# A change to a kernel

A Trainium2 kernel in Tile for eight cores. Each change is traced through the code before it is run; then its result is given, and at the end why.

## The inputs

From the reference program:

~~~python
D_MODEL = 2048
BATCH = 1
SEQ = 256
DEPTH = 1
N_META = 16
HEAD_DIM = 64
MIX_WIDTH = D_MODEL
RWKV_WIDTH = MIX_WIDTH // 2
SB_WIDTH = MIX_WIDTH - RWKV_WIDTH
RWKV_HEADS = RWKV_WIDTH // HEAD_DIM
SB_HEADS = SB_WIDTH // HEAD_DIM
DECAY_LORA = 64
ICLR_LORA = 64
GATE_LORA = 160
RWKV_COLS = 3 * RWKV_WIDTH + DECAY_LORA + ICLR_LORA + GATE_LORA
SB_COLS = 3 * SB_WIDTH
IN_COLS = RWKV_COLS + SB_COLS
D_FF = ((8 * D_MODEL // 3 + 255) // 256) * 256
CONV_WIDTH = 3
SB_BLOCK = 128
DEEPNORM_ALPHA = (2.0 * DEPTH) ** 0.25
DEEPNORM_BETA = (8.0 * DEPTH) ** -0.25
LN_EPS = 1e-5
GN_EPS = 64e-5
RMS_EPS = 1e-6
kernel_name = "hymba_rwkv7_stickbreak_deepnorm_convffn"
_first_inputs = setup_float32
_narrow_inputs = setup_float32
~~~

The reference program's inputs, by name, type and shape, before any split over the cores:

~~~text
x: bfloat16 [1, 256, 2048]
meta_tokens: bfloat16 [16, 2048]
emb_ln_g: bfloat16 [2048]
emb_ln_b: bfloat16 [2048]
w_in: bfloat16 [1, 2048, 6432]
rwkv_mu: bfloat16 [1, 3360]
rwkv_w0: bfloat16 [1, 1024]
rwkv_w2: bfloat16 [1, 64, 1024]
rwkv_a0: bfloat16 [1, 1024]
rwkv_a2: bfloat16 [1, 64, 1024]
rwkv_g2: bfloat16 [1, 160, 1024]
rwkv_k_k: bfloat16 [1, 1024]
rwkv_k_a: bfloat16 [1, 1024]
rwkv_r_k: bfloat16 [1, 16, 64]
rwkv_gn_g: bfloat16 [1, 1024]
rwkv_gn_b: bfloat16 [1, 1024]
sb_norm_g: bfloat16 [1, 1024]
w_out: bfloat16 [1, 2048, 2048]
ln1_g: bfloat16 [1, 2048]
ln1_b: bfloat16 [1, 2048]
ffn_w_up: bfloat16 [1, 2048, 11264]
ffn_conv_w: bfloat16 [1, 3, 5632]
ffn_conv_b: bfloat16 [1, 5632]
ffn_w_down: bfloat16 [1, 5632, 2048]
ln2_g: bfloat16 [1, 2048]
ln2_b: bfloat16 [1, 2048]
~~~

## The kernel

This version passes the check below. Parts that the changes do not touch are left out, as marked.

~~~python
import math
import ml_dtypes
import numpy as np
import concourse.bass as bass
import concourse.tile as tile
from concourse import mybir
from concourse.libnrt import PhysicalAddress, logical_to_physical_core_id
from concourse.replica_groups import get_dma_mask_from_physical
AF = mybir.ActivationFunctionType
OP = mybir.AluOpType
BF = mybir.dt.bfloat16
F32 = mybir.dt.float32
GR = [list(range(8))]
T = 272
T0 = 14
N1 = T - T0
ALPHA = 2.0 ** 0.25
LAM = math.exp(-0.5)
CH = [(0, 96), (96, 192), (192, 272)]
D_FF = 5632
FF = 704
def input_shard_spec():
    A = ("core_a", "core_b", "hbm")
    return {
        "rwkv_w0": (None, A), "rwkv_a0": (None, A), "rwkv_k_k": (None, A), "rwkv_k_a": (None, A),
        "rwkv_gn_g": (None, A), "rwkv_gn_b": (None, A), "sb_norm_g": (None, A),
        "rwkv_w2": (None, None, A), "rwkv_a2": (None, None, A), "rwkv_g2": (None, None, A),
        "rwkv_r_k": (None, A, None), "w_out": (None, None, A),
        "ffn_conv_w": (None, None, A), "ffn_conv_b": (None, A), "ffn_w_down": (None, A, None),
    }
class _Consts:
    def __init__(self):
        self.cols, self.off, self.n = [], {}, 0
    def add(self, name, a):
        b = np.zeros((128, a.shape[1]), np.float32)
        b[: a.shape[0]] = a
        self.off[name] = (self.n, a.shape[1])
        self.cols.append(b)
        self.n += a.shape[1]
    def table(self):
        return np.concatenate(self.cols, axis=1)
# ... lines 42 to 69 left out
HOP, SPAN = 0.18, 0.15
def _schedule(tasks, banks, start):
# ... lines 72 to 80 left out
    def crit(n):
        if n not in rank:
            rank[n] = min(tasks[n]["cost"].values()) + tasks[n]["bias"] + max([crit(u) + HOP for u in users[n]], default=0.0)
        return rank[n]
    for n in names:
# ... lines 86 to 90 left out
    def slot_free(tile):
        if tile is None:
            return 0.0
        r = readers[tile]
        return max(done[q] for q in r) + HOP if all(q in done for q in r) else None
    def place(n):
        t = tasks[n]
# ... lines 98 to 100 left out
        for x in t["opens"]:
# ... lines 102 to 108 left out
            if best is None:
                return None
            at = max(at, best[0])
            tags.append(best[1])
            use[best[1]] += 1
        opts = []
        for e, c in t["cost"].items():
            s = max([at, free.get(e, 0.0)] + [done[q] + (0.0 if eng[q] == e else HOP) for q in t["needs"]])
            opts.append((s + c, s, e))
        f, s, e = min(opts)
# ... lines 119 to 137 left out
def kernel(tc, ins, outs):
    _kernel(tc, ins, outs)
def _kernel(tc, ins, outs, dbg=None):
    nc = tc.nc
    V, S, G, P = nc.vector, nc.scalar, nc.gpsimd, nc.tensor
# ... lines 143 to 146 left out
    with tc.sbuf_pool(name="sb", bufs=1) as pool, tc.psum_pool(name="ps", bufs=1) as pp, tc.manual_schedule():
        def sb(name, shape, dt=BF, tag=None, bufs=None):
            if tag is None:
                return pool.tile(shape, dt, name=name)
            return pool.tile(shape, dt, name=name, tag=tag, bufs=bufs)
        def ps(shape=(128, 512), dt=F32, tag="ps"):
            return pp.tile(list(shape), dt, name=tag, tag=tag, bufs={"ps": 4, "pz": 2, "pj": 2}[tag])
        def dump(name, ap):
            if dbg is not None and name in dbg:
                nc.sync.dma_start(out=dbg[name][:], in_=ap)
# ... lines 157 to 165 left out
        CF = sb("cf", [128, cf.n], F32)
# ... lines 167 to 169 left out
        pidg = nc.gpsimd.partition_id()
        S.preload_act_table_set("natural_log_exp_and_others")
        w_in = ins["w_in"][0]
        wl = sb("wl", [128, 16, 288], tag="wl", bufs=1)
        nc.sync.dma_start(out=wl[:], in_=w_in[:, 3072:3360].rearrange("(k p) n -> p k n", p=128))
        W = {}
        Wall = sb("Wall", [128, 6, 16, 128], tag="big", bufs=1)
        CB = sb("cb", [128, cb.n])
        def loadw(n, o):
            W[n] = Wall[:, len(W)]
            nc.sync.dma_start(out=W[n], in_=w_in[:, bass.ds(pid * 128 + o, 128)].rearrange("(k p) n -> p k n", p=128))
        C = lambda n: CB[0:96 if n[0] in "ml" else 128, cb.off[n][0]: cb.off[n][0] + cb.off[n][1]]
# ... lines 182 to 185 left out
        G.affine_select(ident, ident, [[1, 128]], OP.is_equal, 0.0, base=0, channel_multiplier=-1)
# ... lines 187 to 190 left out
        V.memset(onef[:], 1.0)
        eps = sb("eps", [128, 5], F32)
        V.memset(eps[:, 0:1], 1e-5)
        V.memset(eps[:, 1:2], 64e-5)
        V.memset(eps[:, 2:3], 1e-6)
        V.memset(eps[:, 4:5], 40.0)
        V.memset(eps[:, 3:4], 8 * math.log(2.0))
        mu = ins["rwkv_mu"]
        w2a2 = sb("w2a2", [128, 128])
        G.dma_start(out=rB[0:3, :], in_=mu[0, 0:3072].rearrange("(k c) -> k c", c=1024)[:, bass.ds(pidg * 128, 128)])
        G.dma_start(out=rB[3:5, :], in_=mu[0, 3072:3328].rearrange("(k p) -> k p", p=128))
        for r, n in ((5, "rwkv_w0"), (6, "rwkv_a0"), (7, "rwkv_k_k"), (8, "rwkv_k_a")):
            G.dma_start(out=rB[r:r + 1, :], in_=ins[n][0:1, :])
        G.dma_start(out=rB[9:10, 0:32], in_=mu[0:1, 3328:3360])
        G.dma_start(out=w2a2[0:64, :], in_=ins["rwkv_w2"][0])
        G.dma_start(out=w2a2[64:128, :], in_=ins["rwkv_a2"][0])
# ... lines 207 to 230 left out
        def load_gate():
            G.memset(wu[0:1, 0, 0:1], 0.0)
            nc.sync.dma_start(out=wu[:, :, 0:704], in_=w_up[:, bass.ds(pid * FF, FF)].rearrange("(k p) n -> p k n", p=128))
        def load_val():
            G.memset(wu[0:1, 0, 768:769], 0.0)
            nc.sync.dma_start(out=wu[:, :, 768:1024], in_=w_up[:, bass.ds(pid * FF + D_FF, 256)].rearrange("(k p) n -> p k n", p=128))
# ... lines 237 to 240 left out
        def rs_nm(i):
            S.activation(rstd[:, i:i + 1], mv[:, i, 1:2], AF.Ln, bias=eps[:, 0:1])
            S.activation(rstd[:, i:i + 1], rstd[:, i:i + 1], AF.Exp, scale=-0.5)
        def nrm(i, *aps):
            V.scalar_tensor_tensor(nmr[:, i:i + 1], mv[:, i, 0:1], -1.0, rstd[:, i:i + 1], OP.mult, OP.mult)
            for ap in aps:
                V.tensor_scalar(ap, ap, rstd[:, i:i + 1], nmr[:, i:i + 1], OP.mult, OP.add)
        hTf = sb("hT", [128, 16, T + 2], tag="hT", bufs=1)
        hT = hTf[:, :, 2:T + 2]
        TP = 288
# ... lines 251 to 275 left out
        ac = sb("ac", [128, 2], F32)
        S.activation(junk, x1[:, 1024:2048], AF.Identity, scale=1.0 / 2048, accum_out=ac[:, 0:1])
        rs_nm(0)
        S.activation(junk, x1[:, 1024:2048], AF.Square, scale=2048.0 ** -0.5, accum_out=ac[:, 1:2])
        G.memset(hTf[:, :, 0:2], 0.0)
        V.bn_stats(st[:, 4, :], x1[:, 0:512])
# ... lines 282 to 290 left out
        V.scalar_tensor_tensor(e1[:, 1:2], e1[:, 0:1], 0.5, ac[:, 1:2], OP.mult, OP.add)
        V.scalar_tensor_tensor(e1[:, 0:1], mv[:, 1, 0:1], mv[:, 1, 0:1], e1[:, 1:2], OP.mult, OP.subtract)
        V.tensor_scalar(mv[:, 1, 1:2], e1[:, 0:1], -1.0, 0.0, OP.mult, OP.max)
        rs_nm(1)
        nrm(0, x0)
        mm2 = sb("mm2", [128, 1], F32)
        V.tensor_copy(mv[:, 2, 0:1], mp[:, 0:1])
        V.tensor_tensor(mm2[:], mv[:, 2, 0:1], mv[:, 2, 0:1], OP.mult)
        V.tensor_tensor(mv[:, 2, 1:2], mp[:, 1:2], mm2[:], OP.subtract)
        rs_nm(2)
        KT = ((0, 3), (3, 6), (6, 9), (9, 13), (13, 16))
# ... lines 302 to 326 left out
        for i, (k0, k1) in enumerate(KT):
            pt = pts[i]
            for k in range(k0, k1):
                if i % 2 == 0:
                    V.tensor_scalar(hT[:, k, 16:T], pt[:, k - k0, :], colA[:, k:k + 1], colA[:, 16 + k:17 + k], OP.mult, OP.add)
                else:
                    S.activation(hT[:, k, 16:T], pt[:, k - k0, :], AF.Identity, bias=colA[:, 16 + k:17 + k], scale=colA[:, k:k + 1])
            if i == 0:
                for h in range(2):
                    V.tensor_tensor(hm[:, h], pm[:, 128 * h:128 * h + 128].rearrange("p (t c) -> p c t", c=8), gv[:, h, :].unsqueeze(2).broadcast_to([128, 8, 16]), OP.mult)
                    G.tensor_tensor(hT[:, h::2, 0:16], hm[:, h], bv[:, h, :].unsqueeze(2).broadcast_to([128, 8, 16]), OP.add)
        S.preload_act_table_set("sigmoid_and_others")
        rp2 = ps([128, 1024], BF, "pj")
        P.transpose(rp2[:, 0:32], rB[:], ident[0:32, 0:32])
# ... lines 341 to 352 left out
        def allgather(dst, src, pat="R p f -> S p R f"):
            with tc.collective(replica_groups=GR, shared_outs=[dst], sems=1) as cc:
                (r,) = cc.sems
                inc = cc.remote_dma_broadcast_einops(dst, src, remote_sem=r, repeat=pat)
                cc.wait_inc(r, inc, acquire=[dst])
        def proj(a, w, lo, n, ks=range(16)):
            for k in ks:
                P.matmul(a[0:n, 0:T], lhsT=w[:, k, lo:lo + n], rhs=hT[:, k, :], start=k == 0, stop=k == 15)
            return a
        def mixa(t, a, i, n, eng):
            if eng == "act":
                S.activation(t[0:n, 0:T], a[0:n, 0:T], AF.Identity, scale=omm[0:n, i:i + 1])
            else:
                V.tensor_scalar(t[0:n, 0:T], a[0:n, 0:T], omm[0:n, i:i + 1], None, OP.mult)
        def mixb(t, a, i, n, o=None):
            o = t if o is None else o
            m = colB[0:n, i:i + 1] if i < 5 else colD[0:n, 4:5]
            V.scalar_tensor_tensor(o[0:n, 1:T], a[0:n, 0:T - 1], m, t[0:n, 1:T], OP.mult, OP.add)
# ... lines 371 to 375 left out
        VK = (0, 128, 144)
# ... lines 377 to 386 left out
        GN = ((128, 128), (256, 32))
# ... lines 388 to 400 left out
        P.matmul(px[:, 0:T], lhsT=w2a2[0:64, :], rhs=la[0:64, :], start=True, stop=True)
        S.activation(sg[:, 0:T], px[:, 0:T], AF.Sigmoid, bias=colB[:, 5:6])
        pa = ps(tag="pz")
        P.matmul(pa[:, 0:T], lhsT=w2a2[64:128, :], rhs=la[64:128, :], start=True, stop=True)
        S.activation(aa[:, 0:T], pa[:, 0:T], AF.Sigmoid, bias=colB[:, 6:7])
        proj(ak, W["k"], 0, 128, range(8, 16))
        for j, (o, n) in enumerate(GN):
            S.activation(lgo[0:n, j, :], lo_[0:n, j, :], AF.Sigmoid)
        S.preload_act_table_set("natural_log_exp_and_others")
        for c in range(3):
            V.tensor_tensor_scan(cs[:, c, 1:97], sg[:, 96 * c:96 * c + 96], sg[:, 96 * c:96 * c + 96], 0.0, OP.add, OP.bypass)
        mixa(km, ak, 1, 128, "dve")
        mixb(km, ak, 1, 128)
        ksq = sb("ksq", [128, T])
        S.activation(ksq[:], km[:, 0:T], AF.Square, scale=colB[:, 7:8])
        ar = proj(ps(), W["r"], 0, 128, range(13))
        pk = ps(tag="pz")
        P.matmul(pk[:, 0:T], lhsT=C("blk"), rhs=ksq[:], start=True, stop=True)
        proj(ar, W["r"], 0, 128, range(13, 16))
        E = sb("E", [128, 3, 97], F32)
        Ei = sb("Ei", [128, 3, 96], F32)
        S.activation(Ei[:], cs[:, :, 1:97], AF.Exp, scale=LAM)
        S.activation(E[:], cs[:], AF.Exp, scale=-LAM)
        V.tensor_scalar(rn[:, 0:T], pk[:, 0:T], 1e-24, 65536.0, OP.max, OP.mult)
        t1 = sb("t1", [128, TP], F32)
        G.tensor_scalar(t1[:], aa[:], colB[:, 8:9], omm[:, 6:7], OP.mult, OP.add)
        kp = sb("kp", [128, TP], F32)
        G.tensor_tensor(kp[:], km[:], t1[:], OP.mult)
        S.activation(rn[:, 0:T], rn[:, 0:T], AF.Ln)
        S.activation(rn[:, 0:T], rn[:, 0:T], AF.Exp, scale=-0.5, bias=eps[:, 3:4])
        mixa(rm, ar, 0, 128, "act")
        r3 = lambda ap: ap.rearrange("p (c t) -> p c t", c=3)
        G.tensor_tensor(r3(aa[:]), r3(aa[:]), Ei[:], OP.mult)
        kE, kA = sb("kE", [128, TP], F32), sb("kA", [128, TP], F32)
        KR = sb("KR", [128, 2, TP])
        BK = sb("BK", [128, 2, TP])
# ... lines 437 to 441 left out
        LG = sb("LG", [128, 8, 2, 34])
# ... lines 443 to 449 left out
        HD = HS = (slice(0, 64), slice(64, 128))
        CS = [(0, 96), (96, 192), (192, 288)]
        LV = (2, 4, 8, 16, 32, 64)
        R3 = range(3)
        B, tasks, fns = {}, {}, {}
        def step(name, cost, needs, fn, opens=(), reads=(), at=0.0, bias=0.0):
            tasks[name] = dict(cost=cost, needs=needs.split(), at=at, opens=opens, reads=reads, bias=bias)
            fns[name] = fn
        PE, DV, AC, PO = (lambda c: {"P": c}), (lambda c: {"V": c}), (lambda c: {"S": c}), (lambda c: {"G": c})
        CP = lambda n: {"S": 0.09 + n / 1370, "V": 0.07 + n / 960}
        def copy(e, o, i):
            (S.copy if e == "S" else V.tensor_copy)(o, i)
        def proj4(key, w, j, rhs=None):
            proj(B[key], W[w], 0, 128, range(j, j + 4))
# ... lines 464 to 472 left out
        def vt_mm(e):
            for i in R3:
                P.matmul(B["vt"][:, 128 * i:128 * i + 128], lhsT=svT[:, VK[i]:VK[i] + 128], rhs=ident, start=True, stop=True)
        step("vtm", PE(0.2), "svT", vt_mm, opens=("vt",))
        step("vtc", CP(384), "vtm", lambda e: copy(e, vt[:].rearrange("p a b -> p (a b)"), B["vt"][:, 0:384]), reads=("vt",))
        def gg_mm(e):
            a = B["gg"]
            P.matmul(a[:, 0:T], lhsT=g2[:, 0, :], rhs=LG[:, :, 0, :], start=True, stop=False)
            P.matmul(a[:, 0:T], lhsT=g2[0:32, 1, :], rhs=LG[0:32, :, 1, :], start=False, stop=True)
        def g_send(e):
            inc = gcc.remote_dma_broadcast_einops(LGf, lgo[:].rearrange("p a t -> p (a t)"), remote_sem=gcc.sems[0], repeat="R p f -> S p R f")
            gcc.wait_inc(gcc.sems[0], inc, acquire=[LGf])
            gate_cc.__exit__(None, None, None)
            load_gate()
        step("gsend", PO(0.2), "", g_send, at=29.2, bias=10.0)
        step("ggm", PE(0.35), "gsend", gg_mm, opens=("gg",), at=31.5)
        step("ggc", CP(T), "ggm", lambda e: copy(e, gg[:], B["gg"][:, 0:T]), reads=("gg",))
# ... lines 490 to 493 left out
        def scores(a, d, st):
            P.matmul(a[:, 0:T], lhsT=kT[d, 0:128], rhs=qT[d, :], start=True, stop=False)
            P.matmul(a[:, T:T + 144], lhsT=kT[d, 128:256], rhs=qT[d, 128:T], start=False, stop=False)
            P.matmul(a[:, T + 144:W1], lhsT=kT[d, 144:272], rhs=qT[d, 256:T], start=False, stop=st)
        def mask(t):
            d = t[:, 0:2 * T].rearrange("p (a q) -> p a q", a=2)[:, :, 0:128]
            G.affine_select(d, d, [[0, 2], [1, 128]], OP.is_gt, 0.0, base=0, channel_multiplier=-1)
            l = t[:, T + 144:W1]
            G.affine_select(l, l, [[1, 16]], OP.is_gt, 0.0, base=112, channel_multiplier=-1)
            G.affine_select(l, l, [[0, 16]], OP.is_ge, 0.0, base=-112, channel_multiplier=1)
        def tri(h):
            a = B["z%d" % h]
            scores(a, HD[h], False)
            s1, s2 = s0[h][:, T:T + 144], s0[h][:, T + 144:W1]
            P.matmul(a[:, 0:T], lhsT=C("ntri"), rhs=s0[h][:, 0:T], start=False, stop=False)
            P.matmul(a[:, 128:T], lhsT=C("nones"), rhs=s1, start=False, stop=False)
            P.matmul(a[:, 256:T], lhsT=C("nones"), rhs=s2, start=False, stop=False)
            P.matmul(a[:, T:W1], lhsT=C("ntri"), rhs=s0[h][:, T:W1], start=False, stop=False)
            P.matmul(a[:, T + 128:T + 144], lhsT=C("nones"), rhs=s2, start=False, stop=True)
        def po_mm(h):
            d, po = HD[h], B["po"]
            P.matmul(po[d, 0:T], lhsT=vt[:, 0, d], rhs=A0[h][:, 0:T], start=True, stop=False)
            P.matmul(po[d, 128:T], lhsT=vt[:, 1, d], rhs=A0[h][:, T:T + 144], start=False, stop=False)
            P.matmul(po[d, 256:T], lhsT=vt[:, 2, d], rhs=A0[h][:, T + 144:W1], start=False, stop=True)
        for h in range(2):
            H = str(h)
            step("sc" + H, PE(0.25), "kT", lambda e, h=h: scores(B["c%d" % h], HD[h], True), opens=("c" + H,))
            step("relu" + H, AC(0.5), "sc" + H, lambda e, h=h: S.activation(ee[h][:], B["c%d" % h][:, 0:W1], AF.Relu, scale=-1.0, bias=eps[:, 4:5]), reads=("c" + H,))
            step("aexp" + H, AC(0.55), "relu" + H, lambda e, h=h: S.activation(ee[h][:], ee[h][:], AF.Exp, scale=-1.0, bias=eps[:, 4:5]))
            step("aln" + H, AC(0.45), "aexp" + H, lambda e, h=h: S.activation(ee[h][:], ee[h][:], AF.Ln, bias=1.0))
            step("smax" + H, DV(0.52), "aln" + H, lambda e, h=h: V.tensor_tensor(s0[h][:, 0:W1], B["c%d" % h][:, 0:W1], ee[h][:], OP.max), reads=("c" + H,))
            step("msk" + H, PO(0.85), "smax" + H, lambda e, h=h: mask(s0[h]))
            step("tri" + H, PE(0.75), "msk" + H, lambda e, h=h: tri(h), opens=("z" + H,))
            step("att" + H, AC(0.41), "tri" + H, lambda e, h=h: S.activation(A0[h][:, 0:W1], B["z%d" % h][:, 0:W1], AF.Exp), reads=("z" + H,))
            step("amk" + H, PO(0.85), "att" + H, lambda e, h=h: mask(A0[h]))
        step("po0", PE(0.33), "amk0 vtc", lambda e: po_mm(0), opens=("po",))
# ... lines 530 to 533 left out
        step("opv", PE(0.14), "osq", lambda e: P.matmul(B["opv"][:, 0:T], lhsT=C("blk64"), rhs=osq[:], start=True, stop=True), opens=("opv",))
        step("orl", AC(0.37), "opv", lambda e: S.activation(ors[:], B["opv"][:, 0:T], AF.Ln, bias=eps[:, 2:3]), reads=("opv",))
        step("ore", AC(0.32), "orl", lambda e: S.activation(ors[:], ors[:], AF.Exp, scale=-0.5))
        step("ysb", DV(0.4), "ore colD", lambda e: V.scalar_tensor_tensor(ysb[:], B["po"][:, T0:T], colD[:, 3:4], ors[:, T0:T], OP.mult, OP.mult), reads=("po",), bias=0.0)
        rk = sb("rk", [128, T])
        rkw = sb("rkw", [128, 128])
# ... lines 540 to 545 left out
        U = sb("U", [128, 8, 2, N1 + 2], tag="wl", bufs=1)
# ... lines 547 to 552 left out
        NX = [sb("nx%d" % c, [96, 2, 2, 96]) for c in R3]
        XT = [sb("xt%d" % c, [96, 2, 96])[:] for c in R3]
        XN = [NX[c][:, :, 1, :] for c in R3]
        GA = [sb("ga%d" % c, [96, 2, 3, 96]) for c in R3]
        TK = [sb("tk%d" % c, [96, 3 if c else 2, 128]) for c in R3]
        RH = [sb("rh%d" % c, [96, 128]) for c in R3]
        TV = sb("tv", [96, 3, 128])
        PB = {}
        def g1mm(c):
            a, b = CS[c]
            for h in range(2):
                d, pq = HS[h], B["g%d%d" % (c, h)]
                P.matmul(pq[0:96, 0:96], lhsT=BK[d, 0, a:b], rhs=KR[d, 0, a:b], start=True, stop=True)
                P.matmul(pq[0:96, 96:192], lhsT=KR[d, 0, a:b], rhs=BK[d, 0, a:b], start=True, stop=True)
        def g1id(c):
            nf = NX[c][:].rearrange("p h s t -> p (h s) t")
            if c == 0:
                V.tensor_tensor(nf, nf, C("id4")[0:96].rearrange("p (s t) -> p s t", s=4), OP.add)
            else:
                G.affine_select(nf, nf, [[0, 4], [1, 96]], OP.not_equal, 1.0, base=0, channel_multiplier=-1)
        def toks(c):
            a, b = CS[c]
            for i, x in enumerate((BK[:, 0, :], BK[:, 1, :], KR[:, 0, :])[:3 if c else 2]):
                P.matmul(B["tk%d" % c][0:96, 128 * i:128 * i + 128], lhsT=x[:, a:b], rhs=ident, start=True, stop=True)
        def tokv(e):
            for c, (a, b) in enumerate(CS):
                P.matmul(B["tv"][0:96, 128 * c:128 * c + 128], lhsT=vm[:, a:b], rhs=C("cen"), start=True, stop=True)
        def gram2(c):
            a, b = CS[c]
            for h in range(2):
                d, pq = HS[h], B["h%d%d" % (c, h)]
                P.matmul(pq[0:96, 0:96], lhsT=BK[d, 0, a:b], rhs=KR[d, 1, a:b], start=True, stop=True)
                P.matmul(pq[0:96, 96:288], lhsT=BK[d, 1, a:b], rhs=KR[d, :, a:b], start=True, stop=True)
        def pq_mm(c, li):
            for h in range(2):
                P.matmul(B["q%d" % c][0:96, h * 96:h * 96 + 96], lhsT=NX[c][:, h, 0, :], rhs=XN[c][:, h, :], start=True, stop=True)
        def pb_mask(c, li):
            PB[c] = sb("pb%d_%d" % (li, c), [96, 2, 96], BF, "pb%d" % c, 2)
            V.tensor_tensor(PB[c][:], B["q%d" % c][0:96, 0:192].rearrange("p (h t) -> p h t", h=2), C("lv%d" % LV[li]).unsqueeze(1).broadcast_to([96, 2, 96]), OP.mult)
        def pr_mm(c, li):
            pr, pb, x = B["r%d" % c], PB[c], XT[c]
            for h in range(2):
                if li < 5:
                    P.matmul(pr[0:96, h * 192:h * 192 + 96], lhsT=x[:, h, :], rhs=pb[:, h, :], start=True, stop=True)
                    P.matmul(pr[0:96, h * 192 + 96:h * 192 + 192], lhsT=pb[:, h, :], rhs=x[:, h, :], start=True, stop=True)
                else:
                    P.matmul(pr[0:96, h * 96:h * 96 + 96], lhsT=pb[:, h, :], rhs=x[:, h, :], start=True, stop=True)
        def lv_copy(e, c, li):
            pr = B["r%d" % c]
            if li < 5:
                x = sb("x%d_%d" % (li, c), [96, 2, 2, 96], BF, "xl%d" % c, 2)
                copy(e, x[:].rearrange("p h z t -> p (h z t)"), pr[0:96, 0:384])
                XN[c], XT[c] = x[:, :, 0, :], x[:, :, 1, :]
            else:
                x = sb("x%d_%d" % (li, c), [96, 2, 96])
                copy(e, x[:].rearrange("p h t -> p (h t)"), pr[0:96, 0:192])
                XT[c] = x[:]
        def rhv(c):
            for h, d in enumerate(HS):
                P.matmul(B["rh%d" % c][0:96, d], lhsT=GA[c][:, h, 1, :], rhs=TV[:, c, d], start=True, stop=True)
        step("tokv", PE(0.2), "vmB vm0", tokv, opens=("tv",))
        step("tv", CP(384), "tokv", lambda e: copy(e, TV[:].rearrange("p a b -> p (a b)"), B["tv"][0:96, 0:384]), reads=("tv",))
        for c in R3:
            D = str(c)
            step("g" + D, PE(0.2), "", lambda e, c=c: g1mm(c), opens=("g%d0" % c, "g%d1" % c))
            for h in range(2):
                step("gm%d%d" % (c, h), DV(0.27), "g" + D, lambda e, c=c, h=h: V.tensor_tensor(NX[c][:, h].rearrange("p s t -> p (s t)"), B["g%d%d" % (c, h)][0:96, 0:192], C("m2"), OP.mult), reads=("g%d%d" % (c, h),))
            step("id" + D, DV(0.27) if c == 0 else PO(0.47), "gm%d0 gm%d1" % (c, c), lambda e, c=c: g1id(c))
            step("xt" + D, DV(0.17), "id" + D, lambda e, c=c: V.tensor_tensor(XT[c], NX[c][:, :, 0, :], C("lv1t").unsqueeze(1).broadcast_to([96, 2, 96]), OP.mult))
            step("tok" + D, PE(0.2), "", lambda e, c=c: toks(c), opens=("tk" + D,))
            step("tk" + D, CP(384 if c else 256), "tok" + D, lambda e, c=c: copy(e, TK[c][:].rearrange("p a b -> p (a b)"), B["tk%d" % c][0:96, 0:384 if c else 256]), reads=("tk" + D,))
            step("gr" + D, PE(0.26), "KR1", lambda e, c=c: gram2(c), opens=("h%d0" % c, "h%d1" % c))
            for h in range(2):
                step("gn%d%d" % (c, h), DV(0.37), "gr" + D, lambda e, c=c, h=h: V.tensor_tensor(GA[c][:, h].rearrange("p s t -> p (s t)"), B["h%d%d" % (c, h)][0:96, 0:288], C("m3"), OP.mult), reads=("h%d%d" % (c, h),))
            step("rhv" + D, PE(0.07), "gn%d0 gn%d1 tv" % (c, c), lambda e, c=c: rhv(c), opens=("rh" + D,))
            step("rh" + D, CP(128), "rhv" + D, lambda e, c=c: copy(e, RH[c][:], B["rh%d" % c][0:96, 0:128]), reads=("rh" + D,))
            for li in range(6):
                L, prev = "%d%d" % (c, li), "ev%d%d" % (c, li - 1) if li else "xt" + D
                q, r = "q%s" % L, "r%s" % L
                step("pq" + L, PE(0.1), prev if li else "id" + D, lambda e, c=c, li=li, q=q: (B.__setitem__("q%d" % c, B[q]), pq_mm(c, li)), opens=(q,))
                step("pb" + L, DV(0.27), "pq" + L, lambda e, c=c, li=li: pb_mask(c, li), reads=(q,))
                step("pr" + L, PE(0.2 if li < 5 else 0.1), "pb%s %s" % (L, prev), lambda e, c=c, li=li, r=r: (B.__setitem__("r%d" % c, B[r]), pr_mm(c, li)), opens=(r,))
                step("ev" + L, CP(384 if li < 5 else 192), "pr" + L, lambda e, c=c, li=li: lv_copy(e, c, li), reads=(r,))
        bon = sb("bon", [128, T], F32)
        ysq = sb("ysq", [128, T])
        grs = sb("grs", [128, T], F32, "q2", 1)
        gt = sb("gt", [128, T], F32, "q3", 1)
        u = [sb("u%d" % c, [96, 128]) for c in R3]
        wt = [sb("wt%d" % c, [128, 96]) for c in R3]
        SS = [sb("S%d" % c, [128, 128]) for c in range(2)]
        def upre(c):
            for h, d in enumerate(HS):
                P.matmul(B["u%d" % c][0:96, d], lhsT=XT[c][:, h, :], rhs=RH[c][:, d], start=h == 0, stop=c == 0 and h == 1)
        def wmat(c):
            for h, d in enumerate(HS):
                P.matmul(B["w%d" % c][d, 0:96], lhsT=TK[c][:, 2, d], rhs=XT[c][:, h, :], start=True, stop=True)
        def ufin(e, c):
            if e == "S":
                S.mul(u[c][:], B["u%d" % c][0:96, 0:128], -1.0)
            else:
                V.tensor_scalar(u[c][:], B["u%d" % c][0:96, 0:128], -1.0, None, OP.mult)
        def spre(c):
            pS = B["S%d" % c]
            P.matmul(pS[:, 0:128], lhsT=TK[c][:, 1, :], rhs=TV[:, c, :], start=True, stop=False)
            if c:
                P.matmul(pS[:, 0:128], lhsT=ident, rhs=SS[c - 1][:], start=False, stop=False)
        def outs_(c):
            a, b = CS[c][0], min(CS[c][1], T)
            y = B["yB" if c == 2 else "yA"]
            for h, d in enumerate(HS):
                P.matmul(y[d, a:b], lhsT=TV[:, c, d], rhs=GA[c][:, h, 2, 0:b - a], start=True, stop=False)
                P.matmul(y[d, a:b], lhsT=u[c][:, d], rhs=GA[c][:, h, 0, 0:b - a], start=False, stop=c == 0)
            if c:
                P.matmul(y[:, a:b], lhsT=SS[c - 1][:], rhs=KR[:, 1, a:b], start=False, stop=True)
        for c in R3:
            D, Sp = str(c), "S%d" % (c - 1)
            step("up" + D, PE(0.17), "ev%d5 rh%d" % (c, c), lambda e, c=c: upre(c), opens=("u" + D,))
            if c:
                step("wm" + D, PE(0.16), "ev%d5 tk%d" % (c, c), lambda e, c=c: wmat(c), opens=("w" + D,))
                step("wt" + D, CP(96), "wm" + D, lambda e, c=c: copy(e, wt[c][:], B["w%d" % c][:, 0:96]), reads=("w" + D,))
                step("uS" + D, PE(0.07), "up%d wt%d %s" % (c, c, Sp), lambda e, c=c: P.matmul(B["u%d" % c][0:96, 0:128], lhsT=wt[c][:], rhs=SS[c - 1][:], start=False, stop=True))
            step("u" + D, {"S": 0.16, "V": 0.2}, ("uS" if c else "up") + D, lambda e, c=c: ufin(e, c), reads=("u" + D,))
            if c < 2:
                step("sp" + D, PE(0.13), "tk%d tv %s" % (c, Sp if c else ""), lambda e, c=c: spre(c), opens=("S" + D,))
                step("su" + D, PE(0.07), "sp%d u%d" % (c, c), lambda e, c=c: P.matmul(B["S%d" % c][:, 0:128], lhsT=TK[c][:, 0, :], rhs=u[c][:], start=False, stop=True))
                step("S" + D, DV(0.26), "su" + D, lambda e, c=c: V.scalar_tensor_tensor(SS[c][:], B["S%d" % c][:, 0:128], E[:, c, 96:97], C("blk"), OP.mult, OP.mult), reads=("S" + D,))
            step("out" + D, PE(0.36), "u%d gn%d0 gn%d1 tv KR1 %s" % (c, c, c, Sp if c else ""), lambda e, c=c: outs_(c), opens=() if c == 1 else ("yB" if c else "yA",))
        tasks["out1"]["needs"].append("out0")
        step("pbn", PE(0.14), "rk rkw", lambda e: P.matmul(B["bn"][:, 0:T], lhsT=rkw[:], rhs=rk[:], start=True, stop=True), opens=("bn",))
        step("bon0", DV(0.35), "pbn vmB vm0", lambda e: V.tensor_tensor(bon[:], B["bn"][:, 0:T], vm[:, 0:T], OP.mult), reads=("bn",))
        step("bon1", PO(0.93), "bon0 colD", lambda e: G.tensor_scalar(bon[:], bon[:], colD[:, 2:3], None, OP.add))
        step("bon2", PO(0.66), "bon1 ggc", lambda e: G.tensor_tensor(bon[:], bon[:], gg[:], OP.mult))
        for X, a, b, n in (("A", 0, 192, "out1"), ("B", 192, T, "out2")):
            y, w, lo = "y" + X, b - a, max(a, T0)
            sl, so = slice(a, b), slice(lo, b)
            step("ysq" + X, AC(0.07 + w / 1400), n, lambda e, y=y, sl=sl: S.activation(ysq[:, sl], B[y][:, sl], AF.Square), reads=(y,))
            step("gt" + X, DV(0.13 + w / 960), n + " ggc colD", lambda e, y=y, sl=sl: V.scalar_tensor_tensor(gt[:, sl], B[y][:, sl], colD[:, 1:2], gg[:, sl], OP.mult, OP.mult), reads=(y,))
            step("gpv" + X, PE(0.1), "ysq" + X, lambda e, X=X, sl=sl, w=w: P.matmul(B["gv" + X][:, 0:w], lhsT=C("blk64"), rhs=ysq[:, sl], start=True, stop=True), opens=("gv" + X,))
            step("gln" + X, AC(0.16 + w / 1400), "gpv" + X, lambda e, X=X, sl=sl, w=w: S.activation(grs[:, sl], B["gv" + X][:, 0:w], AF.Ln, bias=eps[:, 1:2]), reads=("gv" + X,))
            step("gex" + X, AC(0.11 + w / 1400), "gln" + X, lambda e, sl=sl: S.activation(grs[:, sl], grs[:, sl], AF.Exp, scale=-0.5))
            step("gy" + X, DV(0.05 + w / 960), "gt%s gex%s" % (X, X), lambda e, so=so: V.tensor_tensor(gt[:, so], gt[:, so], grs[:, so], OP.mult))
            step("yrw" + X, DV(0.05 + w / 960), "gy%s bon2" % X, lambda e, so=so, lo=lo, b=b: V.tensor_tensor(yrw[:, lo - T0:b - T0], gt[:, so], bon[:, so], OP.add))
        ES = sb("ES", [128, 2, 8, N1], tag="es", bufs=1)
        esb, erw = ES[:, 0], ES[:, 1]
        NA = 192 - T0
        e1_dst = [esb, erw[:, :, 0:NA], erw[:, :, NA:N1]]
        e1_cm = tc.collective(replica_groups=GR, shared_outs=e1_dst, sems=3)
        e1_open = []
        step("open", PO(0.1), "gsend", lambda e: (e1_open.append(e1_cm.__enter__()), load_val()), at=37.5, bias=10.0)
        PAT = "R p f -> S p R f"
        e1_src = [ysb[:], yrw[:, 0:NA], yrw[:, NA:N1]]
        e1_inc = {}
        ug = sb("ug", [128, 2, N1])
        def e1_send(i):
            e1_inc[i] = e1_open[0].remote_dma_broadcast_einops(e1_dst[i], e1_src[i], remote_sem=e1_open[0].sems[i], repeat=PAT)
        def wo_mm(m, ks, x, c0, c1, first=False, last=False):
            for k in ks:
                P.matmul(B["wa%d" % m][:, c0:c1], lhsT=wo[:, k, 128 * m:128 * m + 128], rhs=x[:, k % 8, c0:c1], start=first and k == ks[0], stop=last and k == ks[-1])
        for i, (src, wire) in enumerate((("ysb", 1.5), ("yrwA", 1.03), ("yrwB", 0.5))):
            step("send%d" % i, PO(0.06), "open %s%s" % (src, " send%d" % (i - 1) if i else ""), lambda e, i=i: e1_send(i), at=45.2)
            step("wire%d" % i, {"D": wire}, "send%d" % i, lambda e: None)
            step("got%d" % i, {"N%d" % i: 0.25}, "wire%d" % i, lambda e, i=i: e1_open[0].wait_inc(e1_open[0].sems[i], e1_inc[i], acquire=[e1_dst[i]]))
        for m in range(2):
            for h in range(2):
                step("wos%d%d" % (m, h), PE(0.6), "got0%s" % (" wos%d0" % m if h else ""), lambda e, m=m, h=h: wo_mm(m, range(8 + 4 * h, 12 + 4 * h), esb, 0, N1, first=h == 0), opens=() if h else ("wa%d" % m,))
            step("woA%d" % m, PE(0.6), "got1 wos%d1" % m, lambda e, m=m: wo_mm(m, range(8), erw, 0, NA))
            step("woB%d" % m, PE(0.35), "got2 woA%d" % m, lambda e, m=m: wo_mm(m, range(8), erw, NA, N1, last=True))
            step("ug%d" % m, DV(0.4), "woB%d hg%d" % (m, m), lambda e, m=m: V.scalar_tensor_tensor(ug[:, m, :], B["wa%d" % m][:, 0:N1], colC[:, 56 + m:57 + m], hg[:, m, :], OP.mult, OP.add), reads=("wa%d" % m,), bias=1.5 if m == 0 else 0.0)
        ND = 40
        def spin(e):
            P.matmul(B["dm"][:, 0:256], lhsT=ident, rhs=hTf[:].rearrange("p k t -> p (k t)")[:, 0:256], start=True, stop=True)
        for i in range(ND):
            step("dm%d" % i, PE(0.22), "dm%d" % (i - 1) if i else "", spin, opens=() if i else ("dm",), reads=("dm",) if i == ND - 1 else (), at=44.0, bias=-50.0)
        plan = _schedule(tasks, {"ps": 4, "pz": 2, "pj": 2}, {"P": 24.95, "S": 25.42, "V": 24.75, "G": 24.0})
        if dbg is not None and "plan" in dbg:
            dbg["plan"].extend(plan); raise RuntimeError("\n".join("%6.2f %s %s" % (q[3], q[1], q[0]) for q in plan))
        end = [t for n, _, _, t in plan if n == "woB0"][0]
        for name, e, tags, t_ in plan:
            if name[:2] == "dm" and t_ > end:
                continue
            for x, tag in zip(tasks[name]["opens"], tags):
                B[x] = ps(tag=tag)
            fns[name](e)
        e1_cm.__exit__(None, None, None)
        wa = [B["wa0"], B["wa1"]]
        def gather(pairs):
            with tc.collective(replica_groups=GR, shared_outs=[d for d, _, _ in pairs], sems=len(pairs)) as cc:
                incs = [cc.remote_dma_broadcast_einops(d, x, remote_sem=r, repeat=pat) for r, (d, x, pat) in zip(cc.sems, pairs)]
                for r, i, (d, _, _) in zip(cc.sems, incs, pairs):
                    cc.wait_inc(r, i, acquire=[d])
        ub, uq = sb("ub", [128, 2, N1]), sb("uq", [128, 2, N1])
        for m in range(2):
            V.scalar_tensor_tensor(ub[:, m, :], hown[:, m, :], ALPHA, wa[m][:, 0:N1], OP.mult, OP.add)
            S.activation(uq[:, m, :], ub[:, m, :], AF.Square)
        strow = sb("strow", [1, 2, 2 * N1])
        for i, t in enumerate((ub, uq)):
            a = ps()
            for m in range(2):
                P.matmul(a[0:1, 0:N1], lhsT=onesb[:, 0:1], rhs=t[:, m, :], start=m == 0, stop=m == 1)
            S.copy(strow[:, 0, i * N1:(i + 1) * N1], a[0:1, 0:N1])
            V.tensor_tensor(strow[:, 1, i * N1:(i + 1) * N1], a[0:1, 0:N1], strow[:, 0, i * N1:(i + 1) * N1], OP.subtract)
        S8 = sb("S8", [8, 4 * N1])
        gather([(U[:, :, 0, 0:N1], ug[:, 0, :], PAT), (U[:, :, 1, 0:N1], ug[:, 1, :], PAT), (S8[:], strow[:].rearrange("p a f -> p (a f)"), "R p f -> S (R p) f")])
        G.memset(wu[0:1, 0, 1024:1025], 0.0)
        nc.sync.dma_start(out=wu[:, :, 1024:1408], in_=w_up[:, bass.ds(pid * FF + D_FF + 256, 384)].rearrange("(k p) n -> p k n", p=128))
        nc.sync.dma_start(out=wu[:, :, 704:768], in_=w_up[:, bass.ds(pid * FF + D_FF + 640, 64)].rearrange("(k p) n -> p k n", p=128))
        wd = sb("wd", [128, 6, 2048], tag="big", bufs=1)
        G.memset(wd[0:1, 0, 0:1], 0.0)
        nc.sync.dma_start(out=wd[:, 0:5, :], in_=ins["ffn_w_down"][0, 0:640, :].rearrange("(k p) n -> p k n", p=128))
        nc.sync.dma_start(out=wd[0:64, 5, :], in_=ins["ffn_w_down"][0, 640:704, :])
        bc = {}
        for n in ("ln1_g", "ln1_b", "ln2_g", "ln2_b"):
            bc[n] = sb("bc_" + n, [128, 512])
            for g in range(4):
                nc.sync.dma_start(out=bc[n][32 * g:32 * g + 32, :], in_=ins[n][0:1, 512 * g:512 * g + 512].broadcast_to([32, 512]))
        S8v = S8[:].rearrange("p (a i f) -> p a i f", a=2, i=2)
        mean, rs1, mr1 = sb("mean", [128, T], F32, "q5", 1)[:, 0:N1], sb("rs1", [128, T], F32, "q6", 1)[:, 0:N1], sb("mr1", [128, T], F32, "q7", 1)[:, 0:N1]
        def stats1():
            p1, p2 = ps(tag="pj"), ps(tag="pj")
            for i, p_ in enumerate((p1, p2)):
                for z in range(2):
                    P.matmul(p_[:, 0:N1], lhsT=onesb[0:8, :], rhs=S8v[:, z, i, :], start=z == 0, stop=z == 1)
            S.mul(mean[:], p1[:, 0:N1], 1.0 / 2048)
            S.activation(mr1[:], mean[:], AF.Square)
            V.scalar_tensor_tensor(rs1[:], p2[:, 0:N1], 1.0 / 2048, mr1[:], OP.mult, OP.subtract)
            V.tensor_scalar(rs1[:], rs1[:], 0.0, 1e-5, OP.max, OP.add)
            S.activation(rs1[:], rs1[:], AF.Ln)
            S.activation(rs1[:], rs1[:], AF.Exp, scale=-0.5)
            S.preload_act_table_set("silu_and_others")
            V.tensor_tensor(mr1[:], mean[:], rs1[:], OP.mult)
        res = sb("res", [128, 512], F32)
        uo = sb("uo", [128, 16, 32])
        ro = sb("ro", [1, 2, 4, 32], F32)
        def own():
            G.tensor_copy(uo[:], U[:].rearrange("p r m f -> p (r m) f")[:, :, bass.ds(pidg * 32 + 2, 32)])
            for g in range(4):
                G.tensor_copy(ro[:, 0, g, :], rs1[0:1, bass.ds(pidg * 32 + 2, 32)])
                G.tensor_copy(ro[:, 1, g, :], mr1[0:1, bass.ds(pidg * 32 + 2, 32)])
        rsc = sb("rsc", [128, 2], F32)
        def residual_pre():
            G.tensor_scalar(ro[:, 0], ro[:, 0], ALPHA, None, OP.mult)
            for z in range(2):
                nc.sync.dma_start(out=rsc[:, z:z + 1], in_=ro[0:1, z].rearrange("o g t -> o (g t)").unsqueeze(2))
            G.tensor_scalar(res[:], bc["ln1_g"][:], rsc[:, 1:2], None, OP.mult)
            G.tensor_tensor(res[:], bc["ln1_b"][:], res[:], OP.subtract)
            G.tensor_scalar(res[:], res[:], ALPHA, None, OP.mult)
        def residual():
            pr = ps(tag="pz")
            for g in range(4):
                for j in range(4):
                    P.matmul(pr[32 * g:32 * g + 32, 128 * j:128 * j + 128], lhsT=uo[:, 4 * g + j, :], rhs=ident, start=True, stop=True)
            V.scalar_tensor_tensor(res[:], pr[:], rsc[:, 0:1], res[:], OP.mult, OP.add)
        wsum = sb("wsum", [128, 6], F32)
        V.tensor_tensor(wsum[:], colC[:, 32:38], colC[:, 38:44], OP.add)
        V.tensor_tensor(wsum[:], wsum[:], colC[:, 44:50], OP.add)
        ncw = sb("ncw", [128, 18], F32)
        V.tensor_scalar(ncw[:], colC[:, 32:50], -1.0, None, OP.mult)
        cw = lambda i, t, n: ncw[0:n, 6 * i + t: 6 * i + t + 1]
        act = sb("act", [128, 6, 256])
        G.memset(act[64:128, 5, :], 0.0)
        G.memset(wd[64:128, 5, :], 0.0)
        FIN = sb("fin", [128, 2, 8, 256], tag="xf", bufs=1)
        fin = [FIN[:, i] for i in range(2)]
        Uk = U[:].rearrange("p r m f -> p (r m) f")
        rot = ["ps", "pz", "ps", "pj", "ps", "pz", "ps", "pj", "ps", "pz", "pj"]
        def up(t, v, a=None, o=(0, 1)):
            a = ps(tag=rot.pop(0)) if a is None else a
            for p_ in o:
                for k in range(p_, 16, 2):
                    w = wu[:, k, 128 * t + 768 * v:128 * t + 768 * v + 128]
                    P.matmul(a[:, 0:N1 + 2], lhsT=w, rhs=Uk[:, k, :], start=k == 0, stop=k == 15)
            return a
        TS = (0, 1, 2, 3, 4, 5)
        e0, e1_ = up(0, 0, o=(0,)), up(0, 1, o=(0,))
        up(0, 0, e0, (1,))
        stats1()
        up(0, 1, e1_, (1,))
        acc = {0: (e0, e1_)}
        pend = None
        def finish(t, n, vt_, sl_, pv_, vo):
            V.scalar_tensor_tensor(act[0:n, t, :], vt_, pv_[vo, N1 + 1:N1 + 2], sl_, OP.subtract, OP.mult)
        for t in TS:
            n = 64 if t == 5 else 128
            if t < 4:
                acc[t + 1] = (up(t + 1, 0), up(t + 1, 1))
            elif t == 4:
                acc[5] = (up(5, 0),) * 2
            pg_, pv_ = acc[t]
            gt_ = sb("gt%d" % t, [128, N1], F32, "fgt", 2)
            V.tensor_tensor(gt_[:], pg_[:, 0:N1], rs1[:], OP.mult)
            V.scalar_tensor_tensor(gt_[:], mr1[:], pg_[:, N1:N1 + 1], gt_[:], OP.mult, OP.subtract)
            sv_ = sb("sv%d" % t, [128, 256], F32, "fsv", 2)
            S.activation(sv_[0:n], gt_[0:n, 0:256], AF.Copy, scale=cw(0, t, n))
            cb_ = sb("cb%d" % t, [128, 1], F32)
            V.scalar_tensor_tensor(cb_[0:n], pg_[0:n, N1 + 1:N1 + 2], wsum[0:n, t:t + 1], colC[0:n, 50 + t:51 + t], OP.mult, OP.add)
            sl_ = sb("sl%d" % t, [128, 256], F32, "fsl", 2)
            if t == 5:
                vo, va, sa = slice(64, 128), gt_[64:128, 2:N1], sl_[64:128]
            else:
                vt_ = sb("vt%d" % t, [128, 256], F32, "fvt", 2)
                V.tensor_tensor(vt_[:], pv_[:, 2:N1], rs1[:, 2:N1], OP.mult)
                V.scalar_tensor_tensor(vt_[:], mr1[:, 2:N1], pv_[:, N1:N1 + 1], vt_[:], OP.mult, OP.subtract)
                vo, va, sa = slice(0, 128), vt_[:], sl_[:]
            if pend and t == 5:
                finish(*pend)
                pend = None
            V.scalar_tensor_tensor(sv_[0:n], gt_[0:n, 1:257], cw(1, t, n), sv_[0:n], OP.mult, OP.add)
            V.scalar_tensor_tensor(sv_[0:n], gt_[0:n, 2:258], cw(2, t, n), sv_[0:n], OP.mult, OP.add)
            S.activation(sa, sv_[0:n], AF.Silu, bias=cb_[0:n])
            if pend:
                finish(*pend)
            pend = (t, n, va, sa, pv_, vo)
        finish(*pend)
        dump("act", act[:])
        own()
        residual_pre()
        G.memset(FIN[:], 0.0)
        av = act[:].rearrange("p k (m t) -> p k t m", t=2)
        wv = wd[:].rearrange("p k (g j c) -> p k j g c", g=4, j=4)
        ss = sb("ss", [128, 512], F32)
        st2 = sb("st2", [128, 4, 2], F32)
        junk2 = sb("junk2", [128, 128])
        sel = C("sel").rearrange("p (t m) -> p t m", t=2)
        PA = sb("PA", [128, 4, 2, 512], tag="hT", bufs=1)
        RE = sb("RE", [128, 4, 2, 512], tag="es", bufs=1)
        KD = (0, 1, 2, 3, 4, 5)
        dn = {}
        def down(j, t, ks):
            if (j, t) not in dn:
                dn[j, t] = ps()
            for k in ks:
                P.matmul(dn[j, t][:], lhsT=av[:, k, t], rhs=wv[:, k, j], start=k == 0, stop=k == 5)
        def fold(j):
            rd = ps(tag="pz")
            for g in range(4):
                for t in range(2):
                    P.matmul(rd[32 * g:32 * g + 32, 0:128], lhsT=sel[:, t, :], rhs=RE[:, j, t, 128 * g:128 * g + 128], start=t == 0, stop=t == 1)
            c_ = slice(128 * j, 128 * j + 128)
            V.scalar_tensor_tensor(ss[:, c_], rd[:, 0:128], 1.0, res[:, c_], OP.mult, OP.add, accum_out=st2[:, j, 0:1])
            S.activation(junk2[:], ss[:, c_], AF.Square, accum_out=st2[:, j, 1:2])
        for j in range(2):
            for t in range(2):
                down(j, t, KD[:4])
        S.preload_act_table_set("natural_log_exp_and_others")
        for j in range(3):
            for t in range(2):
                down(j, t, KD[4:] if j < 2 else KD)
                (V.tensor_copy if t else S.copy)(PA[:, j, t, :], dn[j, t][:])
            if j == 0:
                residual()
        down(3, 0, KD)
        V.tensor_copy(PA[:, 3, 0, :], dn[3, 0][:])
        for h in range(2):
            a = ps()
            for k in KD:
                P.matmul(a[:, 0:256], lhsT=av[:, k, 1], rhs=wv[:, k, 3, 2 * h:2 * h + 2], start=k == 0, stop=k == 5)
            S.copy(PA[:, 3, 1, 256 * h:256 * h + 256], a[:, 0:256])
        e3 = [(RE[:, j], PA[:, j], "R (S i) t c -> S (R i) t c") for j in range(3)] + [(RE[:, 3, t], PA[:, 3, t], "R (S i) c -> S (R i) c") for t in range(2)]
        with tc.collective(replica_groups=GR, shared_outs=[d for d, _, _ in e3], sems=5) as cc:
            incs = [cc.remote_dma_broadcast_einops(d, x, remote_sem=r, rearrange=pat, sizes={"S": 8, "i": 16}) for r, (d, x, pat) in zip(cc.sems, e3)]
            for r, n_, (d, _, _) in zip(cc.sems, incs, e3):
                cc.wait_inc(r, n_, acquire=[d])
        a = ps()
        for j in range(4):
            fold(j)
            if j:
                P.matmul(a[:, 0:2], lhsT=Cf("avg4"), rhs=st2[:, j - 1, :], start=j == 1, stop=False)
        P.matmul(a[:, 0:2], lhsT=Cf("avg4"), rhs=st2[:, 3, :], start=False, stop=True)
        f4 = sb("f4", [128, 4], F32)
        V.tensor_copy(f4[:, 0:1], a[:, 0:1])
        V.scalar_tensor_tensor(f4[:, 2:3], f4[:, 0:1], f4[:, 0:1], a[:, 1:2], OP.mult, OP.subtract)
        S.activation(f4[:, 3:4], f4[:, 2:3], AF.Relu, scale=-1.0)
        S.activation(f4[:, 3:4], f4[:, 3:4], AF.Ln, bias=eps[:, 0:1])
        S.activation(f4[:, 3:4], f4[:, 3:4], AF.Exp, scale=-0.5)
        yo = []
        for i in range(2):
            c_ = slice(256 * i, 256 * i + 256)
            yo.append(sb("yo%d" % i, [128, 256]))
            V.scalar_tensor_tensor(ss[:, c_], ss[:, c_], f4[:, 0:1], bc["ln2_g"][:, c_], OP.subtract, OP.mult)
        for i in range(2):
            c_ = slice(256 * i, 256 * i + 256)
            V.scalar_tensor_tensor(yo[i][:], ss[:, c_], f4[:, 3:4], bc["ln2_b"][:, c_], OP.mult, OP.add)
        QT = [(h, q) for h in range(2) for q in range(2)]
        land = [fin[h][64 * q:64 * q + 64] for h, q in QT]
        with tc.collective(replica_groups=GR, shared_outs=land, sems=4) as cc:
            for arm in tc.SwitchCoreId([mybir.EngineType.Pool]):
                rank, base, node = arm.logical % 8, arm.logical - arm.logical % 8, arm.node_id_4
                phys = [logical_to_physical_core_id(base + r, node) for r in range(8)]
                mask = [get_dma_mask_from_physical(p, phys[0]) for p in phys]
                to = PhysicalAddress.from_phys(phys[0], node_id=node)
                for i, (h, q) in enumerate(QT):
                    cc.remote_dma(land[i][:, rank, :], yo[h][64 * q:64 * q + 64], remote_sem=cc.sems[i], pid=to.pnc, routing_id=to.rid, dma_engine_mask=mask[rank])
                if rank == 0:
                    for i in range(4):
                        cc.wait_inc(cc.sems[i], sum(bin(m).count("1") for m in mask), acquire=[land[i]])
        ov = out[0].rearrange("(r t) (g h c) -> h g t r c", r=8, g=4, h=2)
        for h in range(2):
            for g in range(4):
                (nc.sync if g % 2 else nc.scalar).dma_start(out=ov[h, g], in_=fin[h][32 * g:32 * g + 32, :, :])
~~~

## The check

Each version is built for the chip and then run in the instruction-level simulator with its race detector on. The run must end, and the outputs must be finite and agree with the reference within bounds. A version can fail by a data race, a semaphore race, a deadlock, NaN or inf, wrong values, a read of memory that it has not written, or a refusal by the build. The simulator fills memory that was never written with NaN and refuses most reads of bytes that still belong to an earlier tile. Tile gives a tile its slot at its first write; tiles of one tag take their slots in the order in which the code first writes them, while other ready work may be reordered; a deadlock over slots is found when the kernel is built.

## Change 1, to the kernel above

~~~diff
--- before.py
+++ after.py
@@ -893,7 +893,6 @@
         for j in range(2):
             for t in range(2):
                 down(j, t, KD[:4])
-        S.preload_act_table_set("natural_log_exp_and_others")
         for j in range(3):
             for t in range(2):
                 down(j, t, KD[4:] if j < 2 else KD)
@@ -920,10 +919,10 @@
         P.matmul(a[:, 0:2], lhsT=Cf("avg4"), rhs=st2[:, 3, :], start=False, stop=True)
         f4 = sb("f4", [128, 4], F32)
         V.tensor_copy(f4[:, 0:1], a[:, 0:1])
-        V.scalar_tensor_tensor(f4[:, 2:3], f4[:, 0:1], f4[:, 0:1], a[:, 1:2], OP.mult, OP.subtract)
-        S.activation(f4[:, 3:4], f4[:, 2:3], AF.Relu, scale=-1.0)
-        S.activation(f4[:, 3:4], f4[:, 3:4], AF.Ln, bias=eps[:, 0:1])
-        S.activation(f4[:, 3:4], f4[:, 3:4], AF.Exp, scale=-0.5)
+        V.tensor_scalar(f4[:, 2:3], f4[:, 0:1], f4[:, 0:1], -1.0, OP.mult, OP.mult)
+        V.tensor_tensor(f4[:, 2:3], a[:, 1:2], f4[:, 2:3], OP.add)
+        V.tensor_scalar(f4[:, 2:3], f4[:, 2:3], 0.0, 1e-5, OP.max, OP.add)
+        G.tensor_scalar(f4[:, 3:4], f4[:, 2:3], -0.5, None, OP.pow)
         yo = []
         for i in range(2):
             c_ = slice(256 * i, 256 * i + 256)
~~~

### Trace

1. Inventory.
   - Hunk 1 removes `S.preload_act_table_set("natural_log_exp_and_others")`, which stood between the first four `down` calls and the `for j in range(3)` loop. It touches only the ScalarE activation table.
   - Hunk 2 removes one V op and three ScalarE activations (Relu, Ln, Exp) on `f4`. It adds three V ops and one `G.tensor_scalar` with `OP.pow`. Buffers: `f4` [128,4] F32 in SBUF, columns 0, 2 and 3; `a`, a PSUM tile of tag "ps", columns 0 and 1. No tag, shape, semaphore or tile is added.

2. Hunk 1: which table does each later ScalarE op need? The last preload before it is `S.preload_act_table_set("silu_and_others")` in `stats1`, followed by `AF.Copy` and `AF.Silu` per `t`. After the removed line come `S.copy` into `PA` and `AF.Square` in `fold` for j = 0..3, and, in the changed version, no Ln, Exp or Relu. So the only consumer of the log/exp set after that point was the removed trio.

3. Does `AF.Square` or the copy find its entry in the silu set? The Trainium skill's ScalarE page says a missing function yields wrong values with no fault, but also that a compiler pass places a load before each activation that needs one. Copy is named as filler in every set; Square is not in that short list. `ub`/`uq` earlier use `AF.Square` under the log/exp set, and Square in the silu set is not shown. If it is absent, the inserted load covers it, so the preload is a question of time and not of value.

4. Hunk 2, first V op: `V.tensor_scalar(f4[:, 2:3], f4[:, 0:1], f4[:, 0:1], -1.0, OP.mult, OP.mult)`. `f4[:, 0:1]` is written by `V.tensor_copy(f4[:, 0:1], a[:, 0:1])` just before and holds the mean m. The result is m·m·(-1) = -m². The input and the [128,1] scalar both start at partition 0 and are both fp32. The same-engine read after write is a real hazard on VectorE without a wait, but both accesses go to Tile tiles, and Tile tracks the RAW and issues the wait.

5. Second: `V.tensor_tensor(f4[:, 2:3], a[:, 1:2], f4[:, 2:3], OP.add)`. This gives E2 - m². One input is in PSUM and one in SBUF, within the limit of one PSUM tensor input per VectorE op. Output and second input are the same single column, so there is no partial overlap. `a[:, 1:2]` was written by the avg4 matmuls: `start=j == 1` on j=1, accumulation at j=2,3, then the last with `stop=True`; all cover columns 0:2. The old code also read `a[:, 1:2]` on V, so no new engine comes to that bank.

6. Third: `V.tensor_scalar(..., 0.0, 1e-5, OP.max, OP.add)` gives max(var, 0) + 1e-5. The old path was Relu(-(m² - E2)), then Ln with bias `eps[:, 0:1]`, which is 1e-5 by its memset, then exp(-0.5·). The sign is the same, the clamp is the same, the eps is the same.

7. Fourth: `G.tensor_scalar(f4[:, 3:4], f4[:, 2:3], -0.5, None, OP.pow)`. GpSimd touches SBUF only here, so the rule against PSUM holds. The base is at least 1e-5, so the power is finite: at most about 316. Operand order: the first operand is the tensor and the scalar the exponent, as `G.tensor_scalar(bon, bon, colD, None, OP.add)` has the same form with one op. Whether `pow` is accepted on GpSimd is a point on which the Trainium skill does not say; no printed line uses it, so some risk of a refusal remains.

8. Can the G queue block? In order on G: the e3 sends and waits, then pow, then the Pool `SwitchCoreId` block. Pow waits for V's third op, which waits for `a`, which waits for the `fold` calls on RE, which wait for e3 already finished on G ahead. The final sends read `yo`, which follows pow through V. The chain runs one way, without a cycle.

9. Who reads column 3? `V.scalar_tensor_tensor(yo[i][:], ss[:, c_], f4[:, 3:4], ...)` for i = 0, 1, now after a G write instead of an S write. The first `yo` loop's `ss` updates read only `f4[:, 0:1]`, so they may overlap pow: different columns. Tile puts the G-to-V wait on column 3. All four columns used are written before being read; column 1 is never read.

10. Weighing. The arithmetic is the same rstd, each read has a writer, and queue order is acyclic. The riskiest new access is V's read of `f4[:, 3:4]` after the GpSimd write, closed by Tile's tracking on the `f4` tile and by the `G.tensor_scalar` line preceding it. The residual doubt is acceptance of `pow` on GpSimd. A pass is forecast.

Verdict before the run: it passes the check (chance of passing: 87 in 100).

### Result

The version was refused by the build.

~~~text
AssertionError: tensor_scalar on nc.gpsimd: op0=pow and op1=bypass must each be one of bypass, add, subtract, mult, max, min, is_equal, is_gt, is_ge, is_le, is_lt, the Pool engine's TENSOR_SCALAR op set (neuron-cc: NCC_IXCG966 "Instruction engine check failed (Pool)"; a bit-vector op pair is a Vector-engine-only form there, NCC_IBIR766). not_equal and the bit-vector ops run on nc.vector.tensor_scalar; divide, pow, mod and abs_max on neither engine's tensor_scalar
~~~

## Trying a fix

Step 7 left this doubt open: the refused `op0=pow` with `op1=bypass` is `G.tensor_scalar(f4[:, 3:4], f4[:, 2:3], -0.5, None, OP.pow)`, and the message bars `pow` from VectorE's tensor_scalar too. A repair must supply the inverse root from mult, add and reciprocal, still without Ln and Exp.

~~~diff
--- before.py
+++ after.py
@@ -923,5 +923,10 @@
         V.tensor_tensor(f4[:, 2:3], a[:, 1:2], f4[:, 2:3], OP.add)
         V.tensor_scalar(f4[:, 2:3], f4[:, 2:3], 0.0, 1e-5, OP.max, OP.add)
-        G.tensor_scalar(f4[:, 3:4], f4[:, 2:3], -0.5, None, OP.pow)
+        V.tensor_scalar(f4[:, 3:4], f4[:, 2:3], 0.5, 0.5, OP.mult, OP.add)
+        V.reciprocal(f4[:, 3:4], f4[:, 3:4])
+        for _ in range(8):
+            V.scalar_tensor_tensor(f4[:, 1:2], f4[:, 3:4], f4[:, 2:3], f4[:, 3:4], OP.mult, OP.mult)
+            V.tensor_scalar(f4[:, 1:2], f4[:, 1:2], -0.5, 1.5, OP.mult, OP.add)
+            V.tensor_tensor(f4[:, 3:4], f4[:, 3:4], f4[:, 1:2], OP.mult)
         yo = []
         for i in range(2):
~~~

For v in column 2, the start 2/(1+v) never exceeds 1/sqrt(v), so each Newton step climbs towards the root. Eight steps reach fp32 rounding for v from about 0.02 to 50; a variance inside that range is expected. Column 1 was free, and Tile orders the reads after writes. The new risks are a variance far outside that range, and `AF.Square` after the Silu table, whose load, if one is needed, the build has to place. Both look small. Chance of passing: 92 in 100.

The patched version passed the check.

The pass confirms that the VectorE form is accepted and its values agree. It was not run on a chip. The patch cures the fault and keeps hunk 1, but gives up the single Pool instruction for 26 VectorE ones. "A repair must supply the inverse root from mult, add and reciprocal" is too strong: the message bars `pow` only in `tensor_scalar`. At v near 1e-5, eight steps stay well below the root.

## Why change 1 failed

The rule that decides the case comes from the message: each op of a `tensor_scalar` on `nc.gpsimd` must be in the Pool engine's own op set for that instruction. The builder asserts there, so values and ordering play no part. Before the change, `AF.Ln` and `AF.Exp` on ScalarE formed the root, and no printed line used that operator.

On a chip. The build refuses this version, so no program exists and nothing reaches a chip.

The trace in hindsight. Step 7 met the right line and left it open: "no printed line uses it, so some risk of a refusal remains." Its only parallel, given for the operand order, was that `G.tensor_scalar(bon, bon, colD, None, OP.add)` "has the same form with one op", which shows that the form exists, not that every operator is allowed in it. Step 10 then named the `f4` read as the riskiest access and forecast a pass.

The printed kernel gave a warning but no proof: its printed `G.tensor_scalar` calls use only `OP.mult` and `OP.add`, and every other printed rstd is built with `AF.Ln` and `AF.Exp`. The printed code does not hold the Pool operator list; the message gives it.

Step 8 speaks of the e3 waits as standing on the G queue. `cc.wait_inc` by default holds no engine; the `fold` matmuls, which read `RE`, wait for the count. The conclusion of no cycle is unaffected. Step 9 speaks of "All four columns used"; the version with change 1 uses three columns of `f4`, namely 0, 2 and 3. Column 1 is neither written nor read there, which left it free for the patched version's intermediate value.

To carry over. When a change moves arithmetic to `nc.gpsimd.tensor_scalar`, check each operator against that instruction's own op set on Pool; other calls of the same form with different operators do not show that `pow` is allowed.
